# A change to a kernel

A Trainium2 kernel in raw Bass. Each change is traced through the code before it is run; then its result is given, and at the end why.

## The inputs

From the reference program:

~~~python
D_MODEL = 1024
BATCH = 1
SEQ = 512
DEPTH = 2
POOL_GROUPS = 4
POOL_WINDOWS = (2, 4, 8, 16)
POOL_WIDTH = 3 * D_MODEL // 8
POOL_GROUP_DIM = POOL_WIDTH // POOL_GROUPS
CONV_WIDTH = 3 * D_MODEL // 8
HEAD_DIM = 64
DIL_CONFIGS = ((128, 1), (512, 4), (2048, 16))
HEADS_PER_GROUP = 4
ATTN_HEADS = HEADS_PER_GROUP * len(DIL_CONFIGS)
ATTN_WIDTH = ATTN_HEADS * HEAD_DIM
ATTN_OUT_WIDTH = HEADS_PER_GROUP * HEAD_DIM
ROT_DIM = HEAD_DIM // 4
ROPE_THETA = 500000.0
QUERY_BLOCK = 128
N_BRANCHES = 3
IN_SPLITS = (POOL_WIDTH, CONV_WIDTH, CONV_WIDTH, CONV_WIDTH, ATTN_WIDTH, ATTN_WIDTH, ATTN_WIDTH, N_BRANCHES * D_MODEL)
IN_WIDTH = POOL_WIDTH + 3 * CONV_WIDTH + 3 * ATTN_WIDTH + N_BRANCHES * D_MODEL
MEM_LEN = 256
MEM_HEADS = 4
MEM_HEAD_DIM = D_MODEL // 8
MEM_WIDTH = MEM_HEADS * MEM_HEAD_DIM
D_FF = ((8 * D_MODEL // 3 + 127) // 128) * 128
CONV_K = 3
RMS_EPS = 1e-6
GRID_W = 64
CTX_LEN = 256
ROPE_THETA_2 = 10000.0
NORM_EPS = 1e-6
NEG_INF = -1e30
C_V = 64
def setup_inputs(seed=0):
    out = dict(first_inputs(seed))
    for name, value in second_inputs(seed + 1).items():
        if name != "x":
            out[name + "_2"] = value
    return out
def setup_inputs(seed=0):
    import zlib
    import numpy as np
    out = dict(_drawn_inputs(seed))
    spreads = {}
    factors = {'ada_b_2': 5.683,
     'norm_g_2': 3.206,
     'ab_sink_2': 64.0,
     'diff_lambda_2': 8.0,
     'diff_subln_g_2': 8.0,
     'mla_q_norm_g_2': 8.0,
     'mla_kv_norm_g_2': 7.593}
    for name, (base, spread) in spreads.items():
        noise = np.random.default_rng([zlib.crc32(name.encode()), seed]).standard_normal(out[name].shape)
        drawn = base * np.exp(spread * noise) if base else spread * noise
        out[name] = jnp.asarray(drawn.astype(out[name].dtype))
    for name, factor in factors.items():
        out[name] = (out[name] * factor).astype(out[name].dtype)
    return out
~~~

## The kernel

This version passes the check below. Parts that the changes do not touch are left out, as marked.

~~~python
from contextlib import ExitStack
import numpy as np
import concourse.bass as bass
from concourse import mybir
ALU = mybir.AluOpType
ACT = mybir.ActivationFunctionType
F32 = mybir.dt.float32
F32R = mybir.dt.float32r
BF16 = mybir.dt.bfloat16
I32 = mybir.dt.int32
AX_X = mybir.AxisListType.X
P = 128
# ... lines 13 to 68 left out
    def at(self, sem, k, view=""):
        return self.here.get((sem.name, view), 0) + k
# ... lines 71 to 77 left out
def two_blocks(nc, A, out):
    with ExitStack() as ctx:
# ... lines 80 to 100 left out
        ones = keep("ones", [P, P])
        ident = keep("ident", [P, P])
# ... lines 103 to 110 left out
        hh = keep("hh", [P, KT, TC], F32R)
        hl = keep("hl", [P, KT, TC], F32R)
# ... lines 113 to 214 left out
        ob = [ctx.enter_context(nc.psum_tensor(f"ob{i}", [P, 512], F32)) for i in range(2)]
# ... lines 216 to 227 left out
        def sem(name):
            return ctx.enter_context(nc.semaphore(name))
# ... lines 230 to 247 left out
        act_step, dve_step = sem("act_step"), sem("dve_step")
# ... lines 249 to 295 left out
        s_tr, s_copied, s_pv = sem("s_tr"), sem("s_copied"), sem("s_pv")
# ... lines 297 to 309 left out
        def bank(s, T, M=P):
# ... lines 311 to 359 left out
        def tail(e, c, n):
            s, (tiles, w, _) = n % RING, slabs[n]
# ... lines 362 to 372 left out
        def mm3(e, o, wh, wl, xh, xl, first, last):
            e.matmul(o, wh, xh, start=first, stop=False)
            e.matmul(o, wh, xl, start=False, stop=False)
            return e.matmul(o, wl, xh, start=False, stop=last)
        def slab(e, c, T, xh, xl, kts, M=P, fresh=0, free=True, c0=0, w0=0, ready=h_ready, late=range(KT)):
# ... lines 378 to 381 left out
            for j, (k, xk, rows) in enumerate(kts):
                if fresh and xk in late:
                    e.wait_ge(ready, c.next(ready, fresh, view="slab"))
                for i in range(b):
                    cols = slice(c0 + i * n, c0 + i * n + n)
                    mm = mm3(e, bank(s, T, M)[:, i, :], whi[0:rows, w, k, w0:w0 + M], wlo[0:rows, w, k, w0:w0 + M],
                             xh[0:rows, xk, cols], xl[0:rows, xk, cols], j == 0, j == len(kts) - 1)
# ... lines 389 to 398 left out
        def pe_stats(e, c, T, between=None):
            b, n = nb(T)
            e.wait_ge(pt_free, c.next(pt_free))
            for k in range(KT):
# ... lines 403 to 405 left out
                for i in range(b):
                    mm = e.matmul(pt[:, i, 0:n], ones[:, :], sq[:, k % 2, i * n:i * n + n],
# ... lines 408 to 415 left out
        def pe_wave(e, c, T, xh, xl, M=P, fresh=1, free=True, stats=False):
            at = []
            for _ in range(2):
# ... lines 419 to 424 left out
            for w, s in at:
                for k in range(KT):
                    if s == at[0][1]:
                        if stats:
                            e.wait_ge(sq_ready, c.next(sq_ready))
                            e.matmul(pt[:, 0, 0:T], ones[:, :], sq[:, k % 2, 0:T], start=k == 0, stop=k == KT - 1)\
                             .then_inc(sq_used, 1)
                        e.wait_ge(h_ready, c.next(h_ready, fresh, view="slab"))
                    for i in range(b):
                        cols = slice(i * n, i * n + n)
                        mm = mm3(e, bank(s, T, M)[:, i, :], whi[:, w, k, 0:M], wlo[:, w, k, 0:M], xh[:, k, cols],
                                 xl[:, k, cols], k == 0, k == KT - 1)
                mm.then_inc(slab_done, 1)
        def act_boundary(e, c, g, half=None):
            for k in range(KT):
# ... lines 440 to 442 left out
                e.activation(hh[:, k, 0:SEQ], xres[:, k, 0:SEQ], ACT.Copy, scale=g(k)).then_inc(h_hi, 1)
# ... lines 444 to 447 left out
        def dve_boundary(e, c, g, y=None, G=None):
            if y is not None:
                e.wait_ge(rstd_ready, c.next(rstd_ready))
            for k in range(KT + 1):
# ... lines 452 to 457 left out
                if k:
                    e.wait_ge(h_hi, c.next(h_hi))
                    e.scalar_tensor_tensor(out=hl[:, k - 1, 0:SEQ], in0=xres[:, k - 1, 0:SEQ], scalar=g(k - 1),
                                           in1=hh[:, k - 1, 0:SEQ].bitcast(F32), op0=ALU.mult, op1=ALU.subtract)\
# ... lines 462 to 469 left out
        def act_prenorm(e, c, T, segs):
# ... lines 471 to 476 left out
            act_apply(e, c, hh, range(KT), segs)
        def act_apply(e, c, hi, tiles, segs):
            for k in tiles:
                for a, b, _, B in segs:
# ... lines 481 to 485 left out
        def dve_apply(e, c, src, hi, lo, tiles, segs):
            e.wait_ge(rstd_ready, c.next(rstd_ready))
            tiles = list(tiles)
            def scaled(k):
                for a, b, Acol, _ in segs:
# ... lines 491 to 493 left out
            for k in tiles:
# ... lines 495 to 498 left out
                for a, b, _, B in segs:
# ... lines 500 to 508 left out
        def dve_prenorm(e, c, segs):
            dve_apply(e, c, xres, hh, hl, range(KT), segs)
        def pe_linear_y(e, c, T, xh, xl, kt, ready, ada=(), flush=None, features=False, behind=None):
            kts = KF if features else [(k, k, P) for k in range(kt)]
            def body(e, i):
                for j in range(2):
                    slab(e, c, T, xh, xl, kts, fresh=1 if ready and i + j == 0 else 0, ready=ready,
# ... lines 516 to 523 left out
        def act_linear_y(e, c, T=None, y=None, ctx_too=False, ada=(), behind=None):
# ... lines 525 to 529 left out
            for m in range(KT):
# ... lines 531 to 542 left out
                if ctx_too:
                    e.wait_ge(t_ready, c.next(t_ready))
                    e.activation(hh[:, m, SEQ:TC], t2[:, m % 2, SEQ:TC], ACT.Identity, bias=G2(1, 1)(m)).then_inc(h_hi, 1)
            if ctx_too:
                head(e, c)
        def dve_linear_y(e, c, T, y, first=True, last=True, ada=(), flush=None, ctx_too=False):
            def lower(k):
                e.wait_ge(h_hi, c.next(h_hi))
                e.scalar_tensor_tensor(out=hl[:, k, SEQ:TC], in0=t2[:, k % 2, SEQ:TC], scalar=G2(1, 1)(k),
                                       in1=hh[:, k, SEQ:TC].bitcast(F32), op0=ALU.add, op1=ALU.subtract).then_inc(h_ready, 1)
# ... lines 553 to 586 left out
        def pe_side(e, c, widths, xh, xl, fresh):
# ... lines 588 to 591 left out
            for k in range(KT):
                e.wait_ge(h_ready, c.next(h_ready, fresh, view="slab"))
                for w, s, T in at:
                    b, n = nb(T)
                    for i in range(b):
                        mm = mm3(e, bank(s, T)[:, i, :], whi[:, w, k, :], wlo[:, w, k, :], xh[:, k, i * n:i * n + n],
                                 xl[:, k, i * n:i * n + n], k == 0, k == KT - 1)
                    if k == KT - 1:
                        mm.then_inc(slab_done, 1)
        def pe_postnorm(e, c, T, sums=ysum):
            b, n = nb(T)
            e.wait_ge(pt_free, c.next(pt_free))
            e.wait_ge(ysum_ready, c.next(ysum_ready))
            for i in range(b):
                mm = e.matmul(pt[:, i, 0:n], ones[:, :], sums[:, i * n:i * n + n], start=True, stop=True)
            mm.then_inc(ystat_done, 1)
        def pe_ynorm(e, c, T):
            b, n = nb(T)
            e.wait_ge(pt_free, c.next(pt_free))
            e.wait_ge(ysq_used, c.next(ysq_used, 5))
            for part, done in ((ysum, 0), (sq[:, 0, :], 7), (sq[:, 1, :], 1)):
                if done:
                    e.wait_ge(ysq_ready, c.next(ysq_ready, done))
                for i in range(b):
                    mm = e.matmul(pt[:, i, 0:n], ones[:, :], part[:, i * n:i * n + n], start=done == 0, stop=done == 1)
            mm.then_inc(ystat_done, 1)
        def act_postnorm(e, c, T, to=None):
            e.wait_ge(ystat_done, c.next(ystat_done))
            act_rstd(e, c, T, to=to)
        def dve_postnorm(e, c, T, y, segs, r=rstd):
            e.wait_ge(rstd_ready, c.next(rstd_ready))
            def scaled(k):
                for a, b, G in segs:
                    e.scalar_tensor_tensor(out=t2[:, k % 2, a:b], in0=y[:, k, a:b], scalar=G(k),
                                           in1=r[:, a:b], op0=ALU.mult, op1=ALU.mult).then_inc(dve_step, 1)
            scaled(0)
            for k in range(KT):
                e.wait_ge(dve_step, c.next(dve_step, len(segs)))
                if k + 1 < KT:
                    if k:
                        e.wait_ge(x_ready, c.next(x_ready))
                    scaled(k + 1)
                e.tensor_tensor(xres[:, k, 0:T], xres[:, k, 0:T], t2[:, k % 2, 0:T], ALU.add).then_inc(x_ready, 1)
            e.wait_ge(x_ready, c.next(x_ready, 2))
        def same(ap):
            return ap
        def by_residue(ap):
            return ap.rearrange("p (i a b) -> p a b i", a=2, b=2)
        ptf = pt[:, :, :].rearrange("p b n -> p (b n)")
        MX, NB, DEN, RD, ES, CF = 0, 4, 8, 12, 16, 24
        NB1, DEN1, RD1 = 34, 36, 38
        def scores_of(t, m):
            return acc[t["s"][m]][:, :, :].rearrange("p b n -> p (b n)")
        def instances(its):
            first, n = [], 0
            for t in its:
                first.append(n)
                n += len(t["maps"])
            return first, n
        def ends(tick):
            return tick and tick[3]
        def share(kt, n):
            return [(kt * i // n, kt * (i + 1) // n) for i in range(n)]
        def over(j, kt, n):
            return [(j, a, b, b == kt) for a, b in share(kt, n)]
        COPIED_FIRST = 3
        MAKES = ("rope", "plain", "v", "kv", "pool", "conv2", "feat")
        def jbank(s):
            return ob[1][:, :] if s is None else one(s)
        def turned_values(j, s):
            at = ob[0][:, P:] if s is None else jbank(s)
# ... lines 663 to 669 stand in the diff
            used, slot = [None, None], {}
            if its:
                take(e, c, acc_free + [pt_free])
            def ready(k):
                if c0 + k > c.at(s_ready, 0):
                    e.wait_ge(s_ready, c.next(s_ready, c0 + k - c.at(s_ready, 0)))
            def scores(n):
                side = [(n, m) for m in range(len(its[n]["maps"]))]
                if its[n].get("pair"):
                    if n % 2:
                        return
                    side = [(n, 0), (n + 1, 0)]
                for k, m in side:
                    b = its[k]["s"][m]
                    if used[b] is not None:
                        masked, i = used[b]
                        e.wait_ge(s_nb if masked else s_probs, c.at(s_nb if masked else s_probs, i + 1))
                    used[b] = (its[k]["mask"] is not None, first[k] + m)
                pieces = len(its[n]["maps"][0])
                for p in range(pieces):
                    for x in range(3):
                        for k, m in side:
                            q_hi, q_lo, k_hi, k_lo, at = its[k]["maps"][m][p]
                            mm = e.matmul(scores_of(its[k], m)[:, at:at + k_hi.shape[-1]], q_lo if x == 2 else q_hi,
                                          k_lo if x == 1 else k_hi, start=x == 0, stop=x == 2)
                            if p == pieces - 1 and x == 2:
                                mm.then_inc(s_scores, 1)
            def copied(again):
                if slot.get("turned"):
                    e.wait_ge(vt_free, c.next(vt_free))
                slot["turned"] = again
            def values(j):
                e.wait_ge(s_raw, c.at(s_raw, raws))
                if not wide:
                    copied(True)
                elif j["kind"] == "kv":
                    e.wait_ge(s_full, c.at(s_full, fulls))
                for i, cols in enumerate(j["tok"]):
                    tr = e.transpose(turned_values(j, slot["s"])[:, i, :], j["raw"][j["r0"]:j["r0"] + j["n"], cols],
                                     ident[j["r0"]:j["r0"] + j["n"], j["r0"]:j["r0"] + j["n"]])
                tr.then_inc(s_vt, 1)
            def part(tick):
                j, k0, k1, last = tick
                t = jobs[j]
                if "early" in t and t["early"] < 0:
                    slot["was"], slot["s"] = slot.get("s"), early[t["early"]][1]
                    return
                if k0 == 0:
                    if "early" in t:
                        slot["work"] = early[t["early"]][0]
                    elif t.get("fetch", True) and t["kind"] != "feat":
                        slot["work"] = weights(e, c)
                    slot["was"] = slot.get("s")
                    if wide:
                        slot["s"] = c.turn("slab")
                        claim(e, c, slot["s"], SEQ)
                    else:
                        slot["s"] = None
                        e.wait_ge(proj_free, c.next(proj_free))
                    if t.get("stats"):
                        e.wait_ge(pt_free, c.next(pt_free))
                s = slot["s"]
                if t["kind"] == "feat":
                    e.wait_ge(ob_free[0], c.at(ob_free[0], 1 + t["after"] - slot.get("pv", 0)))
                    if t.get("normed") is not None:
                        e.wait_ge(heads_normed, 6 * t["normed"] + 6)
                    for r in range(t["src"].shape[1]):
                        mm = e.transpose(jbank(s)[:, r * P:r * P + P], t["src"][:, r, :], ident[:, :])
                    mm.then_inc(s_job, 1)
                    return
                w = slot["work"]
                cols = slice(t.get("c0", 0), t.get("c0", 0) + t["T"])
                for i, (k, xk, rows) in list(enumerate(t["kts"]))[k0:k1]:
                    if t.get("stats"):
                        e.wait_ge(sq_ready, c.next(sq_ready))
                        e.matmul(pt[:, 0, 0:SEQ], ones[:, :], sq[:, k % 2, 0:SEQ], start=k == 0, stop=k == KT - 1)\
                         .then_inc(sq_used, 1)
                    if t.get("fresh"):
                        e.wait_ge(h_ready, c.next(h_ready, t["fresh"], view="slab"))
                    mm = mm3(e, jbank(s)[0:t["M"], 0:t["T"]], whi[0:rows, w, k, 0:t["M"]], wlo[0:rows, w, k, 0:t["M"]],
                             xh[0:rows, xk, cols], xl[0:rows, xk, cols], i == 0, i == len(t["kts"]) - 1)
                if last:
                    mm.then_inc(slab_done if t.get("done", True) else s_job, 1)
            before = None
            for n in range(-1, max(N + 1, len(ticks))):
                tick = ticks[n + 1] if n + 1 < len(ticks) else None
                over_ = jobs[before[0]] if ends(before) else dict(kind="")
                vt = over_ if over_["kind"] in ("v", "kv") else None
                raws += vt is not None
                fulls += over_["kind"] in ("kv", "feat") or over_["kind"] == "plain" and not over_.get("rx")
                if n + 1 < N:
                    ready(its[n + 1]["need"])
                    scores(n + 1)
# ... lines 763 to 771 stand in the diff
                            e.wait_ge(s_copied, c.at(s_copied, 2 * n))
                        mm = e.matmul(ob[0][:, 0:t["dv"]], sq[:, 0, j * P:j * P + P], vj, start=j == 0,
                                      stop=j == len(t["v"]) - 1)
                    mm.then_inc(s_pv, 1)
                if vt and not (wide and tick):
                    values(vt)
                if 0 <= n < N:
                    t = its[n]
                    if len(t["maps"]) == 2:
                        combs += 1
                        e.wait_ge(s_comb, c.at(s_comb, combs))
                        src = ysum
                    else:
                        e.wait_ge(s_probs, c.at(s_probs, first[n] + 1))
                        src = t2[:, n % 2, :]
                    if n:
                        e.wait_ge(s_copied, c.at(s_copied, 2 * n))
                    for j in range(len(t["v"])):
                        tr = e.transpose(ptf[:, j * P:j * P + P], src[:, j * P:j * P + P], ident[:, :])
                    tr.then_inc(s_tr, 1)
                if n == N - 1 and N:
                    give(e, acc_free)
                if tick:
                    part(tick)
                if vt and wide and tick:
                    s, slot["s"] = slot["s"], slot["was"]
                    values(vt)
                    slot["s"] = s
                before = tick
                if extra and extra[0] == n:
                    extra[1]()
                if n in hooks:
                    hooks[n]()
            copied(False)
            c.keep("made", c0 + sum(j["kind"] in MAKES for j in jobs))
            for sem_, k in ((s_nb, total), (s_probs, total), (s_comb, combs), (s_copied, 2 * N), (s_raw, raws), (s_full, fulls)):
                c.next(sem_, k)
        def act_flow(e, c, its, jobs, ticks, wide=False, extra=None, hooks={}):
            first, total = instances(its)
            N, sums, raws, combs, dones, fulls = len(its), 0, 0, 0, 0, 0
            def exps(n):
                t = its[n]
                w = len(t["v"]) * P
                if n and len(t["maps"]) == 2 and len(its[n - 1]["maps"]) == 1:
                    e.wait_ge(s_tr, c.at(s_tr, n))
                if n and len(its[n - 1]["maps"]) == 2:
                    e.wait_ge(s_comb, c.at(s_comb, combs))
                for m in range(len(t["maps"])):
                    e.wait_ge(s_nb, c.at(s_nb, first[n] + m + 1))
                    nb_, den = (NB + n % 4, DEN + n % 4) if m == 0 else (NB1 + n % 2, DEN1 + n % 2)
                    bias = small[:, nb_:nb_ + 1]
                    if t["sink"] is not None:
                        e.activation(small[:, ES + n % 4:ES + n % 4 + 1], sink[:, t["sink"]:t["sink"] + 1], ACT.Exp,
                                     bias=bias).then_inc(sink_ready, 1)
                    to = t2[:, n % 2 if len(t["maps"]) == 1 else m, 0:w]
                    src = to if t["mask"] is not None else scores_of(t, m)[:, t["c0"]:t["c0"] + w]
                    e.activation(to, src, ACT.Exp, bias=bias, scale=-1.0 if t["mask"] is not None else t["scale"],
                                 accum_out=small[:, den:den + 1]).then_inc(s_probs, 1)
            before = None
            for n in range(-1, max(N + 1, len(ticks))):
                tick = ticks[n + 1] if n + 1 < len(ticks) else None
                if n + 1 < N:
                    exps(n + 1)
                    combs += len(its[n + 1]["maps"]) == 2
                if ends(before):
                    j = jobs[before[0]]
# ... lines 838 to 841 left out
                if 0 <= n < N:
                    w = len(its[n]["v"]) * P
# ... lines 844 to 847 left out
                    e.activation(sq[:, 0, 0:m], ptf[:, 0:m], ACT.Copy).then_inc(s_copied, 1 if m < w else 2)
                    if m < w:
                        e.activation(sq[:, 0, m:w], ptf[:, m:w], ACT.Copy).then_inc(s_copied, 1)
                    if n == N - 1:
                        e.wait_ge(s_copied, c.next(s_copied, 2 * N))
                        e.sem_inc(pt_free, 1)
                if ends(tick):
                    j = jobs[tick[0]]
                    s = c.turn("acc") if wide else None
# ... lines 857 to 864 left out
                    if j["kind"] in ("v", "kv"):
# ... lines 866 to 874 left out
                        if not wide:
# ... lines 876 to 884 left out
                if extra and extra[0] == n:
                    extra[1]()
                if n in hooks:
                    hooks[n]()
# ... lines 889 to 891 left out
        def dve_flow(e, c, its, jobs, ticks, wide=False, extra=None, hooks={}):
            first, total = instances(its)
            N, his, fulls, vts, combs, dones, slots = len(its), 0, 0, 0, 0, 0, {}
# ... lines 895 to 899 left out
            def maxima(n, m):
                t = its[n]
# ... lines 902 to 922 left out
            def result(n):
                t = its[n]
# ... lines 925 to 929 left out
                if len(t["maps"]) == 1:
                    st(e.reciprocal(col(RD + n % 4), col(DEN + n % 4)))
                    e.tensor_scalar(t["dst"], ob[0][:, 0:t["dv"]], col(RD + n % 4), None, ALU.mult).then_inc(ob_free[0], 1)
                else:
                    st(e.tensor_scalar(t["dst"], ob[0][:, 0:t["dv"]], col(RD + n % 4), None, ALU.mult))
                    e.sem_inc(ob_free[0], 1)
                    st(e.tensor_tensor_reduce(o2[:, :], t["dst"], t["dst"], 1.0, 0.0, ALU.mult, ALU.add, t["ss"]))
            def combine(n):
                w, k = len(its[n]["v"]) * P, n % 2
# ... lines 939 to 1004 left out
            def finish(j, s):
# ... lines 1006 to 1012 left out
                elif j["kind"] in ("v", "kv"):
# ... lines 1014 to 1022 left out
                    if wide:
# ... lines 1024 to 1028 left out
            def begin(i):
                nonlocal fulls, dones
                j = jobs[i]
                s = slots[i] = c.turn("slab") if wide else None
# ... lines 1033 to 1065 left out
            for n in range(-1, max(N + 1, len(ticks))):
                tick = ticks[n + 1] if n + 1 < len(ticks) else None
                if n + 1 < N:
                    for m in range(len(its[n + 1]["maps"])):
                        maxima(n + 1, m)
                if 1 <= n <= N:
                    if ends(before) and jobs[before[0]]["kind"] in ("v", "kv"):
                        e.wait_ge(s_vt, c.at(s_vt, vts + 1))
                    result(n - 1)
                ahead = ends(tick) and jobs[tick[0]]["kind"] == "rope" and jobs[tick[0]].get("rx")
                if ahead:
                    begin(tick[0])
                if ends(before):
                    finish(jobs[before[0]], slots[before[0]])
                if n + 1 < N and len(its[n + 1]["maps"]) == 2:
# ... lines 1081 to 1085 left out
                if extra and extra[0] == n:
                    extra[1]()
                if n in hooks:
                    hooks[n]()
# ... lines 1090 to 1093 left out
        def pe_features(e, c, src, fs, nt):
            take(e, c, [pt_free])
            for i, f in enumerate(fs):
                if i >= (2 if nt == 4 else 1):
                    e.wait_ge(feat_ready, c.next(feat_ready))
                for r in range(nt):
                    o = pt[:, i % 2, r * P:r * P + P] if nt == 4 else pt[:, r // 3, r % 3 * P:r % 3 * P + P]
                    tr = e.transpose(o, src[:, r, f * P:f * P + P], ident[:, :])
# ... lines 1102 to 1139 left out
        def pe_ada_out(e, c):
# ... lines 1141 to 1144 left out
            for j in range(4):
                for v, sums in enumerate(ada_sums(n)):
                    mm = e.matmul(ob[0][:, 2 * j + v:2 * j + v + 1], sums[:, j // 2, j % 2 * P:j % 2 * P + P], edge[:, 4, 0:1],
# ... lines 1148 to 1173 left out
        def dve_ada_out(e, c):
            n = c.count("ada_kept")
            e.wait_ge(ada_out, c.next(ada_out))
            e.tensor_scalar(mods[:, 8 * n:8 * n + 8], ob[0][:, 0:8], 1.0, None, ALU.mult).then_inc(ada_kept, 1)
        CX = {(1, 0): 0, (1, 1): 1, (1, 2): 2, (1, 3): 3, (2, 0): 4, (2, 1): 5}
        def pe_ctx(e, c, step):
# ... lines 1180 to 1182 left out
            if step < 2:
                for b in range(2):
                    if step:
                        e.wait_ge(cx_out, b + 1)
                    for i in range(2):
                        k = 4 * step + 2 * b + i
                        for r in range(2):
                            tr = e.transpose(pt[:, b, (2 * i + r) * P:(2 * i + r + 1) * P], cin[:, r, k * P:k * P + P], ident[:, :])
                    tr.then_inc(cx_done, 1)
            else:
                if step == 2:
                    e.wait_ge(cx_out, 4)
                for k in range(2 * step - 4, 2 * step - 2):
                    e.wait_ge(cx_sq, k + 1)
                    e.matmul(pt[:, 0, 0:CTX], ones[:, :], t2[:, k % 2, SEQ:TC], start=k == 0, stop=k == KT - 1).then_inc(cx_used, 1)
# ... lines 1198 to 1210 left out
        def pe_ffn(e, c, T, ah, al, fresh, stats=False, ctx_too=False, ups=False, behind=None):
            for p, (_, n) in enumerate(FF_PARTS):
                def up(e, i):
                    for j in range(4):
                        if p == i == j == 0:
                            pe_wave(e, c, T, hh, hl, fresh=fresh, stats=stats)
                        elif p or i or j > 1:
                            slab(e, c, T, hh, hl, K8)
# ... lines 1219 to 1227 left out
        def act_ffn(e, c, T, conv, y, l=None, ups=False, behind=None):
# ... lines 1229 to 1231 left out
            for p, (_, n) in enumerate(FF_PARTS):
# ... lines 1233 to 1347 left out
        def _(sp):
# ... lines 1349 to 1351 left out
            sp.dma_start(ident[:], A["ident"]).then_inc(ident_in, 16)
            for r in range(3):
                x_rows(r)
            sp.dma_start(ones[:], A["ones"]).then_inc(loaded, 16)
# ... lines 1356 to 1443 left out
        def _(pool):
# ... lines 1445 to 1449 left out
        def one_each(jobs):
            return [None] + [(j, 0, len(t.get("kts", ())), True) for j, t in enumerate(jobs)]
# ... lines 1452 to 1478 left out
        def its_1(j):
            its = []
            for r in range(RES):
                for h in range(2):
# ... lines 1483 to 1494 left out
                    n = len(its)
                    its.append(dict(maps=[keys], v=v, c0=o, mask=mask1[:, 3 - r:9 - r, :].rearrange("p b n -> p (b n)"), sink=None,
                                    scale=HD ** -0.5, dv=HD, dst=ot1[:, r, h * HD:h * HD + HD], s=(n % 2,), need=-3, need_v=0, pair=True))
            return its
# ... lines 1499 to 1515 left out
        def ticks_mem():
            f = (0, 0, 0, True)
            ticks = over(0, KT, 1) + over(1, KT, 1) + over(2, KT, 2) + over(3, KT, 1) + over(4, KT, 1) + [(5, 0, 0, True)]
            ticks += over(6, KT, 3) + over(7, KT, 1) + [(8, 0, 0, True)] + over(9, KT, 1) + [None, (10, 0, 0, True), None, None, None]
            return ticks + [(11, 0, 0, True)]
# ... lines 1521 to 1536 left out
        def tile_kd():
# ... lines 1538 to 1540 left out
            return [dict(pair[1], done=False, early=i - 3) for i, pair in enumerate(tiles)] +\
                   [dict(pair[0], done=True, early=i) for i, pair in enumerate(tiles)]
        def jobs_ab():
            def values_halves(v):
                return [dict(kind="v", M=P, span=P, T=384, c0=384 * i, n=P, r0=0, tok=all_tok[0:3], v=v[:, 3 * i:3 * i + 3, :],
                             raw=sq[:, 1, :], kts=K8, done=i == 1, fetch=i == 0) for i in range(2)]
            def feat(f, after, t=None):
                return [dict(kind="feat", T=384, span=P, src=ot2[:, 3 * i:3 * i + 3, f * P:f * P + P], hi=hh[:, f, 384 * i:384 * i + 384],
                             lo=hl[:, f, 384 * i:384 * i + 384], after=after, normed=t) for i in range(2)]
            out_ = rope_ab(kgh, kgl) + rope_ab(qgh, qgl) + values_halves(vg)
            for t in range(3):
                out_ += rope_ab(qdh, qdl) + rope_ab(kdh, kdl) + values_halves(vd) + rope_ab(qgh, qgl)
            out_ += feat(0, 36) + feat(2, 36)
            for t in range(4):
                out_ += feat(4 + t, 18 * t + 6, t)
            return out_
        def ticks_ab():
            ticks, j = over(0, KT, 2) + over(1, KT, 1) + over(2, KT, 1) + over(3, KT, 1) + over(4, KT, 1) + over(5, KT, 1), 6
            for t in range(3):
                for i, n in enumerate((3, 1, 3, 1, 2, 2, 3, 1)):
                    ticks += over(j + i, KT, n)
                ticks += [None, None]
                j += 8
            return ticks + [(j + i, 0, 0, True) for i in range(12)]
# ... lines 1565 to 1571 left out
        def its_ab():
            def local(t, h, r):
                rs, cs = slice(h * HD, h * HD + HD), slice(r * P, r * P + P)
                blocks = list(range(max(r - 1, 0), min(r + 2, 4))) if r < 4 else []
                pieces = [(SEQ, TC)] + ([(blocks[0] * P, blocks[-1] * P + P)] if blocks else [])
                order = [4, 5] + blocks
                if r == 0:
                    pieces, order = pieces[::-1], [0, 1, 4, 5]
                keys, at = [], 256
                for a, b in pieces:
                    keys.append((qgh[rs, cs], qgl[rs, cs], kgh[rs, a:b], kgl[rs, a:b], at))
                    at += b - a
                m0 = 3 if r == 0 else 0
                mask = mask2[:, m0:m0 + len(order), :].rearrange("p b n -> p (b n)") if r < 4 else None
                return dict(maps=[keys], v=[vg[:, i, rs] for i in order], c0=256, mask=mask, sink=t + 4 * h, scale=HD ** -0.5,
                            dv=HD, dst=ot2[:, r, t * HD + h * 256:t * HD + h * 256 + HD], s=(h,), need=4 if t == 0 else 6 + 8 * t, need_v=6 + 8 * t, pair=True)
            def diff(t, r):
                def keys(m):
                    rs, cs = slice(m * HD, m * HD + HD), slice(r * P, r * P + P)
                    parts = [(0, SEQ), (SEQ, TC)] if r < 4 else [(SEQ, TC)]
                    return [(qdh[rs, cs], qdl[rs, cs], kdh[rs, a:b], kdl[rs, a:b], a) for a, b in parts]
                return dict(maps=[keys(0), keys(1)], v=[vd[:, i, :] for i in range(0 if r < 4 else 4, 6)], c0=0 if r < 4 else SEQ,
                            mask=None, sink=None, scale=HD ** -0.5, dv=P, dst=ot2[:, r, t * P + 512:t * P + 640], s=(0, 1),
                            ss=hss[:, t * 6 + r:t * 6 + r + 1], need=2 + 8 * t if t else 0, need_v=4 + 8 * t if t else 0)
            its = []
            for t in range(4):
                its += [diff(t, r) for r in range(6)] + [local(t, h, r) for r in range(6) for h in range(2)]
            return its
# ... lines 1600 to 1616 left out
        def tiles_first():
            tiles = [tiles_c((h,)) for h in range(2)]
            for h, (_, kv, ctx) in enumerate(tiles):
                kv["raw"], ctx["raw"] = sq[:, 1 - h, 0:SEQ], sq[:, 1 - h, SEQ:TC]
            return [job for t in tiles for job in t[1:]] + [t[0] for t in tiles]
        def ticks_c():
            ticks = [None]
            for h in range(C_HEADS - 2):
                ticks += over(3 * h, 3, 2) + over(3 * h + 1, 2, 1) + over(3 * h + 2, 2, 1)
            return ticks
# ... lines 1627 to 1638 left out
        TOKEN_SUMS = [pt[:, 0, 0:1], pt[:, 1, 0:1], ob[0][:, 0:1], ob[1][:, 0:1]]
        @block.tensor
        def _(pe):
# ... lines 1642 to 1647 left out
            for r in range(4):
# ... lines 1649 to 1652 left out
                for k in range(KT):
                    tr = pe.transpose(acc[r % 2][:, k // 4, k % 4 * P:k % 4 * P + P], xin[:, r, k * P:k * P + P], ident[:, :])
                    if k % 4 == 3:
                        tr.then_inc(x_turned, 1)
                if r == 2:
                    pe.wait_ge(loaded, 16 * N_LOADS)
                    for t, n in enumerate(PAR_ROWS):
                        w = PG if t == 5 else P
                        tr = pe.transpose(ob[0][0:w, sum(PAR_ROWS[:t]):sum(PAR_ROWS[:t]) + n], prow[0:n, t, 0:w], ident[0:n, 0:n])
# ... lines 1662 to 1665 left out
            def mem_rows(i):
                if i == 0:
                    pe.wait_ge(mem_in, 16)
                for b in range(2):
                    if i:
                        pe.wait_ge(mem_out, b + 1)
                    for j in range(4):
                        k = 4 * i + 2 * b + j // 2
                        tr = pe.transpose(ob[b][:, j * P:j * P + P], min_[:, j % 2, k * P:k * P + P], ident[:, :])
                    tr.then_inc(mem_turned, 1)
            def mem_sums():
                pe.wait_ge(pt_free, c.next(pt_free))
                for k in range(KT):
                    pe.wait_ge(mem_sq, k + 1)
                    pe.matmul(pt[:, 0, 0:CTX], ones[:, :], xin[:, k // 4, k % 4 * CTX:k % 4 * CTX + CTX], start=k == 0,
                              stop=k == KT - 1).then_inc(mem_used, 1)
            with_mem = {2: lambda: mem_rows(0), 4: lambda: mem_rows(1), 7: mem_sums}
            def layer(e, l):
                pe_flow(e, c, [], tiles_1(0), one_each(tiles_1(0)), hh, hl, wide=True, hooks={} if l else with_mem)
                pe_flow(e, c, its_1(0), jobs_1(0), ticks_1(0), hh, hl)
                pe_flow(e, c, [], tiles_1(1), one_each(tiles_1(1)), hh, hl, wide=True, extra=(0, lambda: done_1(e, c, 0)))
                pe_flow(e, c, its_1(1), jobs_1(1), ticks_1(1), hh, hl)
                ws = weights(e, c)
                e.wait_ge(s_ready, c.next(s_ready, c.here["made"] - c.at(s_ready, 0)))
                for g in range(4):
                    s = c.turn("slab")
                    claim(e, c, s, SEQ)
                    mm3(e, one(s)[0:PG, :], whi[0:PG, ws, g, 0:PG], wlo[0:PG, ws, g, 0:PG], poh[0:PG, g, :], pol[0:PG, g, :],
                        True, True).then_inc(slab_done if g == 3 else post_done, 1)
                take(e, c, [proj_free])
                give(e, [proj_free])
                def gates(e, m):
                    for br in range(3):
                        slab(e, c, SEQ, hh, hl, K8)
                        if m == br == 0:
                            done_1(e, c, 1)
                        if br != 1:
                            pe_ada(e, c)
                    if m == 0:
                        e.wait_ge(bi_ready, c.next(bi_ready, 4))
                        past(e, pe_past)
                    slab(e, c, SEQ, bih, bil, KA)
                    w, s = weights(e, c), c.turn("slab")
                    claim(e, c, s, TC)
                    if m == 0:
                        e.wait_ge(feat_ready, c.next(feat_ready, 2, view="slab"))
                    for o, ks in zip((acc[s % 2][:, 0, :], acc[s % 2][:, 1, :]), KBC):
                        for n, (k, xk, _) in enumerate(ks):
                            mm = mm3(e, o, whi[:, w, k, :], wlo[:, w, k, :], bih[:, xk, :], bil[:, xk, :], n == 0,
                                     n == len(ks) - 1)
                    mm.then_inc(slab_done, 1)
                turns(e, c, KT, gates)
                pe_linear_y(e, c, SEQ, mgh, mgl, KT, merged_ready, flush=5)
                e.wait_ge(h_ready, c.next(h_ready, KT, view="slab"))
                pe_ynorm(e, c, SEQ)
                pe_flow(e, c, [], jobs_mem(True), one_each(jobs_mem(True)), hh, hl, wide=True)
                pe_flow(e, c, its_mem(), jobs_mem(False), ticks_mem(), hh, hl)
                e.wait_ge(s_ready, c.next(s_ready, c.here["made"] - c.at(s_ready, 0)))
                pe_linear_y(e, c, SEQ, ofh, ofl, 4, None)
                pe_ynorm(e, c, SEQ)
                pe_ffn(e, c, SEQ, act1h, act1l, 1, stats=True, ctx_too=l == DEPTH - 1)
                pe_ynorm(e, c, SEQ)
            turns(pe, c, DEPTH, layer)
            early = []
            def ctx_part():
                w, s = weights(pe, c), c.turn("slab")
                claim(pe, c, s, SEQ)
                if not early:
                    pe.wait_ge(h_ready, c.next(h_ready, KT, view="slab"))
                for k in range(KT):
                    mm = mm3(pe, one(s)[:, 0:CTX], whi[:, w, k, :], wlo[:, w, k, :], hh[:, k, SEQ:TC], hl[:, k, SEQ:TC],
                             k == 0, k == KT - 1)
                mm.then_inc(s_job, 1)
# ... lines 1739 to 1745 stand in the diff
            pe.wait_ge(s_ready, c.next(s_ready, c.here["made"] - c.at(s_ready, 0)))
            pe_linear_y(pe, c, TC, hh, hl, KT, feat_ready, features=True, ada=range(KT))
            pe_ynorm(pe, c, TC)
            pe_stats(pe, c, TC)
            pe_ffn(pe, c, TC, acth, actl, 2, ups=True)
            pe_ynorm(pe, c, TC)
            pe_stats(pe, c, TC)
            pe_side(pe, c, (SEQ, TC), hh, hl, fresh=2)
            slab(pe, c, TC, hh, hl, K8)
            slab(pe, c, SEQ, hh, hl, K8)
            pe_postnorm(pe, c, TC)
            slab(pe, c, SEQ, hh, hl, K8)
            pe_flow(pe, c, [], tile_kr(), one_each(tile_kr()), hh, hl, wide=True,
                    extra=(-1, lambda: pe_postnorm(pe, c, SEQ, sq[:, 1, :])))
            pe.wait_ge(h_ready, c.next(h_ready, 2, view="slab"))
            pe_flow(pe, c, [], tiles_first(), one_each(tiles_first()), lath, latl, wide=True,
                    extra=(2, lambda: pe.wait_ge(h_ready, c.next(h_ready, 3, view="slab"))))
            pe.wait_ge(kr_ready, 2 * (MH - 1))
            pe_flow(pe, c, its_c(), tiles_c(range(2, C_HEADS)), ticks_c(), lath, latl)
            take(pe, c, [ob_free[0]])
            give(pe, [ob_free[0]])
            pe_features(pe, c, ot3, range(KT), 4)
            pe_linear_y(pe, c, SEQ, o3h, o3l, KT, feat_ready)
            pe_ynorm(pe, c, SEQ)
            pe_stats(pe, c, SEQ)
            def turn_x(m):
                if m % 2:
                    return
                if m == 0:
                    take(pe, c, [proj_free])
                for i in range(2):
                    if m:
                        pe.wait_ge(xt_out, m - 1 + i)
                    for k in range(4):
                        tr = pe.transpose(ob[i][:, k * P:k * P + P], xres[:, 4 * i + k, m // 2 * P:m // 2 * P + P], ident[:, :])
                    tr.then_inc(xt_done, 1)
            pe_ffn(pe, c, SEQ, act1h, act1l, 1, behind=turn_x)
            pe.wait_ge(pt_free, c.next(pt_free))
            pe.wait_ge(xt_out, 8)
            def token_sums(part, r, first, last):
                return pe.matmul(TOKEN_SUMS[r], part[:, r * P:r * P + P], ones[:, 0:1], start=first, stop=last)
            def turn_y(r, ks):
                for k in ks:
                    tr = pe.transpose(acc[r % 2][:, k // 4, k % 4 * P:k % 4 * P + P], yg[:, k, r * P:r * P + P], ident[:, :])
                return tr
            pe.wait_ge(ysq_used, c.next(ysq_used, 5))
            for r in range(4):
                token_sums(ysum, r, True, False)
            pe.wait_ge(ysq_ready, c.next(ysq_ready, 7))
            for r in range(4):
                token_sums(sq[:, 0, :], r, False, False)
            take(pe, c, acc_free)
            pe.wait_ge(yg_ready, KT - 1)
            turn_y(0, range(KT - 1))
            pe.wait_ge(ysq_ready, c.next(ysq_ready))
            for r in range(4):
                token_sums(sq[:, 1, :], r, False, True).then_inc(row_sum, 1)
            pe.wait_ge(yg_last, 1)
            turn_y(0, (KT - 1,)).then_inc(lt_done, 1)
            for r in range(1, 4):
                if r >= 2:
                    pe.wait_ge(lt_out, r - 1)
                turn_y(r, range(KT)).then_inc(lt_done, 1)
        @block.scalar
        def _(act):
            c = Counts()
# ... lines 1812 to 1857 left out
            def mem_copies(i):
                for b in range(2):
                    k = 4 * i + 2 * b
                    act.wait_ge(mem_turned, 2 * i + b + 1)
                    act.activation(xres[:, k:k + 2, SEQ:TC], ob[b][:, :].rearrange("p (k n) -> p k n", k=2), ACT.Copy)\
# ... lines 1863 to 1873 left out
            def layer(e, l):
                e.wait_ge(gains_ready, c.next(gains_ready))
                act_boundary(e, c, gain(0), None if l else lambda: head(e, c))
                act_flow(e, c, [], tiles_1(0), one_each(tiles_1(0)), wide=True, hooks={} if l else with_mem)
                e.activation(ysum[:, 0:SEQ], rstd[:, 0:SEQ], ACT.Square).then_inc(rx2_ready, 1)
                act_flow(e, c, its_1(0), jobs_1(0), ticks_1(0))
                act_flow(e, c, [], tiles_1(1), one_each(tiles_1(1)), wide=True,
                         extra=(0, lambda: act_features(e, c, bih[:, 7:8, :], (0,), 4, by_residue_1)))
# ... lines 1882 to 1888 left out
                def gates(e, m):
# ... lines 1890 to 1897 left out
                    e.activation(hh[:, m, SEQ:TC], t2[:, m % 2, SEQ:TC], ACT.Copy).then_inc(h_hi, 1)
                    for _ in range(2):
# ... lines 1900 to 1905 left out
                act_flow(e, c, [], jobs_mem(True), one_each(jobs_mem(True)), wide=True)
# ... lines 1907 to 1914 left out
            act_flow(act, c, [], tile_kd(), one_each(tile_kd()), wide=True)
# ... lines 1916 to 1923 left out
            act_flow(act, c, its_ab(), jobs_ab(), ticks_ab(), hooks={60: heads_rooted})
            act_features(act, c, hh, LAST_FEATURES, 6)
# ... lines 1926 to 1946 left out
            act_flow(act, c, [], tile_kr(), one_each(tile_kr()), wide=True, extra=(-1, queries_normed))
            act_flow(act, c, [], tiles_first(), one_each(tiles_first()), wide=True)
# ... lines 1949 to 1953 left out
            def turned_x(m):
                if m < KT - 1:
                    act.activation(yg[:, m, :], y1[:, m, :], ACT.Copy, scale=G2(0, 5)(m)).then_inc(yg_ready, 1)
                if m % 2 == 0:
                    for i in range(2):
                        act.wait_ge(xt_done, m + i + 1)
                        act.activation(xt[:, m // 2, i * 512:i * 512 + 512], ob[i][:, :], ACT.Copy).then_inc(xt_out, 1)
# ... lines 1961 to 1967 left out
        def _(dve):
# ... lines 1969 to 1988 left out
            for r in range(4):
                dve.wait_ge(x_turned, 2 * r + 1)
                dve.tensor_copy(xres[:, 0:4, r * P:r * P + P], acc[r % 2][:, 0, :].rearrange("p (k n) -> p k n", k=4)).then_inc(x_low, 1)
                if r == 2:
                    dve.wait_ge(par_turned, 1)
                    for t, n in enumerate(PAR_ROWS):
                        w, n0 = PG if t == 5 else P, sum(PAR_ROWS[:t])
                        dve.tensor_copy(par[0:w, PAR_AT[t][0], PAR_AT[t][1]:PAR_AT[t][1] + n], ob[0][0:w, n0:n0 + n]).then_inc(set_done, 1)
            dve.wait_ge(set_done, len(PAR_ROWS))
            c.start(x_ready, KT)
            def layer(e, l):
# ... lines 2000 to 2029 left out
                dve_flow(e, c, [], tiles_1(0), one_each(tiles_1(0)), wide=True)
# ... lines 2031 to 2036 left out
                dve_flow(e, c, [], tiles_1(1), one_each(tiles_1(1)), wide=True,
                         extra=(0, lambda: dve_features(e, c, bih[:, 7:8, :], bil[:, 7:8, :], (0,), 4, by_residue_1)))
# ... lines 2039 to 2052 left out
                def gates(e, m):
# ... lines 2054 to 2086 left out
                    e.tensor_tensor(hl[:, m, SEQ:TC], t2[:, m % 2, SEQ:TC], hh[:, m, SEQ:TC].bitcast(F32), ALU.subtract)\
# ... lines 2088 to 2092 left out
                dve_flow(e, c, [], jobs_mem(True), one_each(jobs_mem(True)), wide=True)
# ... lines 2094 to 2102 left out
            dve_flow(dve, c, [], tile_kd(), one_each(tile_kd()), wide=True)
# ... lines 2104 to 2117 left out
            dve_flow(dve, c, its_ab(), jobs_ab(), ticks_ab(), hooks=at_end)
            dve_features(dve, c, hh, hl, LAST_FEATURES, 6)
# ... lines 2120 to 2153 left out
            dve_flow(dve, c, [], tile_kr(), one_each(tile_kr()), wide=True,
                     extra=(-1, lambda: dve_apply(dve, c, lat, lath, latl, range(3), segs_lat(SEQ))))
# ... lines 2156 to 2158 left out
            dve_flow(dve, c, [], tiles_first(), one_each(tiles_first()), wide=True)
# ... lines 2160 to 2172 left out
def constants():
    out = {"ident": np.eye(P, dtype=np.float32), "ones": np.full((P, P), 1.0 / D, np.float32)}
# ... lines 2175 to 2181 left out
    def axial(rows, dim, lo):
        ax = dim // 2
        f = (np.float32(10000.0) ** (-np.arange(0, ax, 2, dtype=np.float32) / np.float32(ax))).astype(np.float32)
        cos, sin = np.ones((P, SEQ), np.float32), np.zeros((P, SEQ), np.float32)
# ... lines 2186 to 2193 left out
    edge = np.ones((P, 5, PAD), np.float32)
# ... lines 2195 to 2225 left out
~~~

## The check

Each version is built for the chip and then run in the instruction-level simulator with its race detector on. The run must end, and the outputs must be finite and agree with the reference within bounds. A version can fail by a data race, a semaphore race, a deadlock, NaN or inf, wrong values, a read of memory that it has not written, or a refusal by the build. The simulator fills memory that was never written with NaN and refuses most reads of bytes that still belong to an earlier tile.

## Change 1, to the kernel above

~~~diff
--- before.py
+++ after.py
@@ -663,7 +663,7 @@
             return at[:, 0:len(j["tok"]) * j["n"]].rearrange("p (t d) -> p t d", d=j["n"])
         def jrelease(e, s):
             e.sem_inc(proj_free if s is None else acc_free[s], 1)
-        def pe_flow(e, c, its, jobs, ticks, xh, xl, wide=False, extra=None, early=(), hooks={}):
+        def pe_flow(e, c, its, jobs, ticks, xh, xl, wide=False, extra=None, early=(), hooks={}, filled=()):
             c0 = c.here.get("made", 0)
             first, total = instances(its)
             N, raws, fulls, combs = len(its), 0, 0, 0
@@ -763,9 +763,12 @@
                 if 1 <= n <= N:
                     t = its[n - 1]
                     ready(t.get("need_v", t["need"]))
-                    e.wait_ge(s_copied, c.at(s_copied, 2 * n - 1))
                     e.wait_ge(ob_free[0], c.next(ob_free[0]))
                     copied(False)
+                    if n in filled:
+                        for _ in range(4):
+                            e.matmul(ob[0][:, 2 * P:3 * P], ones[:, :], ident[:, :], start=True, stop=True)
+                    e.wait_ge(s_copied, c.at(s_copied, 2 * n - 1))
                     slot["pv"] = n
                     for j, vj in enumerate(t["v"]):
                         if j == COPIED_FIRST:
@@ -1739,7 +1742,7 @@
                 early.append((w, s))
             pe_stats(pe, c, SEQ, ctx_part)
             pe_flow(pe, c, [], tile_kd(), one_each(tile_kd()), hh, hl, wide=True, early=early)
-            pe_flow(pe, c, its_ab(), jobs_ab(), ticks_ab(), hh, hl)
+            pe_flow(pe, c, its_ab(), jobs_ab(), ticks_ab(), hh, hl, filled=range(56, 73))
             take(pe, c, [ob_free[0]])
             give(pe, [ob_free[0]])
             pe_features(pe, c, ot2, LAST_FEATURES, 6)
~~~

### Trace

1. Hunks in order.
   - The `pe_flow` signature gains `filled=()`.
   - In the PV section, `e.wait_ge(s_copied, c.at(s_copied, 2 * n - 1))` moves below the `ob_free[0]` wait and `copied(False)`. Between them, for `n in filled`, four `e.matmul(ob[0][:, 2 * P:3 * P], ones[:, :], ident[:, :], start=True, stop=True)` are added: PSUM bank `ob[0]`, columns 256 to 383, no semaphore.
   - The `its_ab` call passes `filled=range(56, 73)`.

2. Operands. `ones` and `ident` are both made by `keep(..., [P, P])` with the same default dtype and lie in SBUF. The output is 128 fp32 columns, 512 bytes inside one 2 KiB bank, written by TensorE. `ones` is already the stationary operand in `pe_stats`, and `ident` is an operand of every transpose. K, M and N are all 128. Both are filled long before: `pe.wait_ge(loaded, 16 * N_LOADS)` stands in the first setup loop, and `ident` serves the transposes there. The products are 1/1024 or 0, so finite.

3. Trip numbers. `its_ab` gives 4 × (6 + 12) = 72 items, so N = 72. `ticks_ab` gives 2 + 5 = 7, then 3 × (16 + 2) = 54, then 12 features: 73 ticks. The loop runs n = -1 to 72. The added matmuls run at n = 56 to 72, all inside `1 <= n <= N`, for items 55 to 71.

4. Do the added writes hit turned values? With `wide` false, `turned_values` uses `ob[0][:, P:]`, three blocks, columns 128 to 511, so columns 256 to 383 overlap. For t = 2 the ticks start at index 43, and its value jobs take ticks 51-52 and 53-54, ending at n = 51 and n = 53. `values` runs one trip later, at n = 52 and n = 54. It sets `slot["turned"]` through `copied(True)`. At n = 55 `copied(False)` takes the `vt_free` wait. From n = 56 no value job remains. The line `e.wait_ge(vt_free, c.next(vt_free))` precedes the first added write. Whoever releases `vt_free` is in omitted lines, but the PV matmul at n = 55 already writes that bank under the same release.

5. Can DVE still be reading the bank? `result` reads `ob[0][:, 0:t["dv"]]` and then increments `ob_free[0]`, by `then_inc` on the read for one map, or by `e.sem_inc(ob_free[0], 1)` after the `st`-wrapped read for two. PE takes one `ob_free[0]` token per trip. With the initial token, trip 56 needs the result of item 54 (written at trip 55) released; trip 72 needs that of item 70. The added matmuls stand after that wait, so no read of an earlier result overlaps them.

6. Could the next DVE read overlap the added writes instead? That read is of the product announced by `mm.then_inc(s_pv, 1)`, on a PV matmul issued after the four. The Trainium skill's PSUM page states that matmuls start and complete in program order, so all four have landed when `s_pv` rises. The exact DVE wait on `s_pv` lies in omitted lines, and the diff leaves it alone.

7. Written bits. `start=True` clears bits over the whole bank. Is a group open there? The previous PV group is finished, and the new one starts afterwards with `start=j == 0`, columns 0 to at most 127. Projections that stay open across ticks, such as ticks 55-57 and 58, use `jbank(None)`, which is `ob[1]`, a separate 2 KiB bank. Features at n = 60 to 71 also go to `ob[1]`. Nothing loses a partial sum.

8. Moved wait: does `sq` stay protected? The first read of `sq[:, 0, ...]` by the PV matmul still follows `s_copied >= 2n-1`; block 3 still follows the `2 * n` wait. The added matmuls do not read `sq`.

9. Deadlock or changed counts? Between the old and new positions are two waits and matmuls without semaphores. PE must pass all three waits before doing anything another engine needs, in either order. `c.at` only reads the `s_copied` base, and `c.next` is called on other semaphores, so values are unchanged. Other `pe_flow` calls get an empty `filled`, and only the wait order changes in them.

10. After the flow, columns 256 to 383 hold values nobody reads. `take(pe, c, [ob_free[0]])` follows, then features in `pt`; later users overwrite what they read.

11. Weighing. No fault was found. The riskiest new access is the write over the former turned-value columns at n = 56; the `vt_free` wait at n = 55 and the `ob_free[0]` wait close it. The fillers should cost only PE time, and the version is forecast to pass.

Verdict before the run: it passes the check (chance of passing: 95 in 100).

### Result

The version passed the check. It also gave the right result on a Trainium2 chip.

## Why change 1 passed

A near version failed with a data race:

~~~text
PsumBankConflict: PSUM bank conflict (core 0): DVE READ(ob0) and the earlier PE WRITE(ob0) both use PSUM bank 6, partitions 0-31, and nothing orders them: the earlier instruction is PE instruction #10496 and engine DVE is only synchronized with PE instructions through #10477.
Prior Instruction I-14829 :  PE Matmult out=[dt.float32@ob0_set+256:[[512, 128], [1, 128]]] in=[dt.float32@ident_59_set:[[128, 128], [1, 128]], dt.float32@ones_58_set:[[128, 128], [1, 128]]] start_tensor_calc=True stop_tensor_calc=True tile_size=(128, 128) tile_position=(0, 0) 
[cut]
~~~

From that version to this one:

~~~diff
--- before.py
+++ after.py
@@ -664,5 +664,5 @@
         def jrelease(e, s):
             e.sem_inc(proj_free if s is None else acc_free[s], 1)
-        def pe_flow(e, c, its, jobs, ticks, xh, xl, wide=False, extra=None, early=(), hooks={}):
+        def pe_flow(e, c, its, jobs, ticks, xh, xl, wide=False, extra=None, early=(), hooks={}, filled=()):
             c0 = c.here.get("made", 0)
             first, total = instances(its)
@@ -764,7 +764,10 @@
                     t = its[n - 1]
                     ready(t.get("need_v", t["need"]))
-                    e.wait_ge(s_copied, c.at(s_copied, 2 * n - 1))
                     e.wait_ge(ob_free[0], c.next(ob_free[0]))
                     copied(False)
+                    if n in filled:
+                        for _ in range(4):
+                            e.matmul(ob[0][:, 2 * P:3 * P], ones[:, :], ident[:, :], start=True, stop=True)
+                    e.wait_ge(s_copied, c.at(s_copied, 2 * n - 1))
                     slot["pv"] = n
                     for j, vj in enumerate(t["v"]):
@@ -1740,8 +1743,5 @@
             pe_stats(pe, c, SEQ, ctx_part)
             pe_flow(pe, c, [], tile_kd(), one_each(tile_kd()), hh, hl, wide=True, early=early)
-            def keep_busy():
-                for _ in range(4):
-                    pe.matmul(ob[0][:, 2 * P:3 * P], ones[:, :], ident[:, :], start=True, stop=True)
-            pe_flow(pe, c, its_ab(), jobs_ab(), ticks_ab(), hh, hl, hooks={n: keep_busy for n in range(56, 72)})
+            pe_flow(pe, c, its_ab(), jobs_ab(), ticks_ab(), hh, hl, filled=range(56, 73))
             take(pe, c, [ob_free[0]])
             give(pe, [ob_free[0]])
~~~

The danger is writing `ob[0]` columns 256 to 383 while DVE still reads the same PSUM bank, as `result` does from `ob[0][:, 0:t["dv"]]`. Disjoint columns give no safety: the PSUM skill page puts collisions at bank × 32-partition quadrant.

Here the four fillers stand after `e.wait_ge(ob_free[0], c.next(ob_free[0]))` and `copied(False)`, so the earlier result's read has ended. The next result's read follows `s_pv`, which is raised by a PV matmul issued after the fillers; matmuls complete in program order, by the same page.

The near version issued the same four matmuls from `keep_busy`, a hook at the end of trips 56 to 71. That place is after the trip's PV matmul had incremented `s_pv` and before the next `ob_free[0]` wait. DVE, released by `s_pv`, reads `ob0` while the fillers write it. The message shows this: a PE write at `ob0_set+256` from `ident` and `ones`, instruction #10496, against a DVE READ(ob0) synchronized with PE only through #10477. That #10477 is the PV matmul is likely; the message does not name it. The differing lines move the fillers behind the wait. The near version was not run on a chip here.

The trace in hindsight. Steps 5 and 6 decided it: the `ob_free[0]` wait before the fillers, `s_pv` after them. No step that the verdict rests on proved false. Step 4's count holds: value ticks end at n = 51 and n = 53, turned at 52 and 54, and `copied(False)` at 55 takes `vt_free`. Step 7's "ticks 55-57 and 58" agrees with the 3 and 1 ticks of the last rope pair, but only the first of the two stays open across ticks; the job of tick 58 opens and closes in that one tick. The slip changes nothing, since both write `ob[1]`. Step 4 rested on left-out lines for who raises `vt_free`, step 6 for the DVE wait on `s_pv`, and step 5 assumed an initial token. The pass shows no race there in the simulator, and the right result on the chip agrees.

To carry over. When extra matmuls are added into a PSUM bank and quadrant that another engine drains, check that they stand after the wait for the drain and that the increment this engine waits for before its next read is on the last of them or on a later matmul, whatever columns they write.
